# A change to a kernel

A Trainium2 kernel in Tile. Each change is traced through the code before it is run; then its result is given, and at the end why.

## The inputs

From the reference program:

~~~python
D_MODEL = 1024
BATCH = 1
SEQ = 1024
DEPTH = 1
DEC_BATCH = 8
DEC_SEQ = 1
PAST_LEN = 2048
PAGE_SIZE = 128
RET_HEADS = 4
RET_DK = 128
RET_DV = 256
RET_QK = RET_HEADS * RET_DK
RET_V = RET_HEADS * RET_DV
RET_CHUNK = 128
SWA_HEADS = 16
SWA_KV_HEADS = 4
SWA_GROUP = SWA_HEADS // SWA_KV_HEADS
SWA_HD = 64
SWA_Q = SWA_HEADS * SWA_HD
SWA_KV = SWA_KV_HEADS * SWA_HD
WINDOW = 128
SWA_BLOCK = WINDOW
ROPE_THETA = 10000.0
EPS = 1e-6
IN_WIDTH = 2 * RET_QK + 2 * RET_V + 2 * SWA_Q + 2 * SWA_KV + 2 * D_MODEL
kernel_name = 'retnet_swa_sink_gated_hybrid_step'
_drawn_inputs = setup_inputs
def setup_inputs(seed: int = 0) -> dict:
    key = jax.random.key(seed)
    ks = jax.random.split(key, 14)
    nrm = jax.random.normal
    f32 = jnp.float32
    swa_cache = min(WINDOW, PAST_LEN)
    return {
        'x_prompt': nrm(ks[0], (BATCH, SEQ, D_MODEL), f32),
        'x_sample': nrm(ks[1], (DEC_BATCH, DEC_SEQ, D_MODEL), f32),
        'state_ret': 0.05 * nrm(ks[2], (DEPTH, DEC_BATCH, RET_HEADS, RET_DK, RET_DV), f32),
        'cache_swa_k': nrm(ks[3], (DEPTH, DEC_BATCH, swa_cache, SWA_KV_HEADS, SWA_HD), f32),
        'cache_swa_v': nrm(ks[4], (DEPTH, DEC_BATCH, swa_cache, SWA_KV_HEADS, SWA_HD), f32),
        'norm_g': 1.0 + 0.02 * nrm(ks[5], (DEPTH, D_MODEL), f32),
        'w_in': nrm(ks[6], (DEPTH, D_MODEL, IN_WIDTH), f32) * D_MODEL ** -0.5,
        'ret_norm_g': 1.0 + 0.02 * nrm(ks[7], (DEPTH, RET_HEADS, RET_DV), f32),
        'swa_q_g': 1.0 + 0.02 * nrm(ks[8], (DEPTH, SWA_HD), f32),
        'swa_k_g': 1.0 + 0.02 * nrm(ks[9], (DEPTH, SWA_HD), f32),
        'swa_sinks': 0.5 * nrm(ks[10], (DEPTH, SWA_HEADS), f32),
        'w_br_ret': nrm(ks[11], (DEPTH, RET_V, D_MODEL), f32) * RET_V ** -0.5,
        'w_br_swa': nrm(ks[12], (DEPTH, SWA_Q, D_MODEL), f32) * SWA_Q ** -0.5,
        'w_out': nrm(ks[13], (DEPTH, D_MODEL, D_MODEL), f32) * D_MODEL ** -0.5,
    }
def setup_inputs(seed=0):
    import zlib
    import numpy as np
    out = dict(_drawn_inputs(seed))
    spreads = {}
    factors = {}
    for name, (base, spread) in spreads.items():
        noise = np.random.default_rng([zlib.crc32(name.encode()), seed]).standard_normal(out[name].shape)
        drawn = base * np.exp(spread * noise) if base else spread * noise
        out[name] = __import__('jax').numpy.asarray(drawn.astype(out[name].dtype))
    for name, factor in factors.items():
        out[name] = (out[name] * factor).astype(out[name].dtype)
    return out
~~~

## The kernel

This version passes the check below. Parts that the changes do not touch are left out, as marked.

~~~python
import numpy as np
import concourse.bacc as bacc
import concourse.bass as bass
import concourse.tile as tile
from concourse import mybir
from concourse.bass_utils import run_bass_kernel_spmd
from concourse.masks import make_identity
F32 = mybir.dt.float32
F32R = mybir.dt.float32r
U32 = mybir.dt.uint32
AF = mybir.ActivationFunctionType
ALU = mybir.AluOpType
AX = mybir.AxisListType
PSUM = bass.MemoryType.PSUM
DRAM = bass.MemoryType.DRAM
P = 128
D = 1024
SEQ = 1024
NS = 8
NT = SEQ // P
KT = D // P
TOK = SEQ + NS
NB = 3
BL = TOK // NB
RH, DK, DV = 4, 128, 256
SH, KVH, G, HD = 16, 4, 4, 64
WIN = 128
PAST = 2048
THETA = 10000.0
EPS = 1e-6
NEG = -1e30
OFF_RQ = 0
OFF_RK = OFF_RQ + RH * DK
OFF_RV = OFF_RK + RH * DK
OFF_RG = OFF_RV + RH * DV
OFF_SQ = OFF_RG + RH * DV
OFF_SK = OFF_SQ + SH * HD
OFF_SV = OFF_SK + KVH * HD
OFF_SG = OFF_SV + KVH * HD
OFF_MR = OFF_SG + SH * HD
OFF_MS = OFF_MR + D
MROW = 40
MLO = 32
KST = 64 + NS
QD = 32
NMISC = 8 + 8 + 2 + 2
RAW = 3
NA1 = 7
XQ = 4
XPOOL = (6,)
QAT = (1, 2, 4)
ROW = [2, 0, 0, 0, 2, 0, 0, 1]
FILL = [3, 2, 2, 2, 9, 9, 9, 4]
TAIL = [2, 4, 4, 5, 3, 5, 5, 2]
def rope_tables(d):
    inv = np.power(THETA, (-np.arange(0, d, 2, dtype=np.float32) / np.float32(d)).astype(np.float64)).astype(np.float32)
    pos = np.concatenate([np.arange(SEQ), np.full(P, PAST)]).astype(np.float32)
    ang = (pos[:, None] * inv[None, :]).astype(np.float32).astype(np.float64)
    return np.cos(ang).astype(np.float32), np.sin(ang).astype(np.float32)
def log_decay():
    e = (1.0 - 2.0 ** (-5.0 - np.arange(RH, dtype=np.float64))).astype(np.float32)
    return np.log(e.astype(np.float64)).astype(np.float32).astype(np.float64)
def shape_constants():
    c, s = rope_tables(DK)
    out = {}
    cols = SEQ + NS
    ct = np.concatenate([c[:cols].T, c[:cols].T], 0)
    st = np.concatenate([s[:cols].T, -s[:cols].T], 0)
    out["c_ropeT"] = np.stack([ct, st], 1)
    tm = np.concatenate([c, s], 1).reshape(NT + 1, P, 128)
    tm[NT] *= DK ** -0.5
    out["c_ropeK"] = tm.transpose(1, 0, 2)
    c2, s2 = rope_tables(HD)
    tm = np.concatenate([c2, s2], 1).reshape(NT + 1, P, HD)
    out["c_ropeS"] = tm.transpose(1, 0, 2)
    lg = log_decay()
    m = np.arange(P)[:, None]
    n = np.arange(P)[None, :]
    sc = DK ** -0.5
    out["c_maskT"] = np.stack([(n >= m) * np.exp(-(m + 1.0) * lg[h]) * sc for h in range(RH)], 1)
    i = np.arange(P)[:, None]
    j = np.arange(P)[None, :]
    out["c_band"] = (j > i) * 1.0
    misc = np.zeros((P, NMISC))
    for h in range(RH):
        misc[:, h] = np.exp((np.arange(P) + 1.0) * lg[h])
        misc[:, 4 + h] = np.exp((P - 1.0 - np.arange(P)) * lg[h]) * sc
    for r in (0, 32, 64):
        misc[r : r + 8, 8:16] = np.eye(8)
    for r in range(P):
        misc[r, 16 + r // HD] = 1.0
        if r % QD < 2 * G:
            misc[r, 18 + r % QD // G] = 1.0
    out["c_misc"] = misc
    return {k: np.ascontiguousarray(v.astype(np.float32)) for k, v in out.items()}
def br_unit(w, c):
    return ("T", ((w, c * P, P),), 0, KT)
def out_unit(half, j):
    return ("o", (("w_out", half * 512, 512),), 2 * j, 2)
def nop(us):
    pass
class Body:
    def __init__(self, tc, ins, outs):
        self.tc, self.nc = tc, tc.nc
        self.loaded = {}
        self.i, self.o = ins, outs
        self.n = 0
    def nm(self, s):
        self.n += 1
        return f"{s}_{self.n}"
    def t(self, pool, shape, tag, dt=F32, bufs=None):
        kw = {} if bufs is None else dict(bufs=bufs)
        return pool.tile(shape, dt, name=self.nm(tag), tag=tag, **kw)
    def copy_hi_lo(self, hi, lo, src, lo_eng):
        self.nc.scalar.activation(out=hi, in_=src, func=AF.Copy)
        lo_eng.tensor_tensor(out=lo, in0=src, in1=hi.bitcast(F32), op=ALU.subtract)
    def rstd(self, ss, n, width, scale, p=P):
        nc, pool = self.nc, self.sm
        ms = self.t(pool, [P, 5], "ms", bufs=4)
        rs = self.t(pool, [P, 5], "rs", bufs=4)
        nc.vector.tensor_scalar(out=ms[:p, :width], in0=ss, scalar1=1.0 / n, scalar2=EPS, op0=ALU.mult, op1=ALU.add)
        nc.gpsimd.tensor_tensor(out=rs[:p, :width], in0=ms[:p, :width], in1=self.nhalf[:p, :width], op=ALU.pow)
        return rs[:p, :width]
    def load_unit(self, spec):
# ... lines 125 to 132 left out
        for name, c0, w in segs:
            src = self.i[name] if name != "w_in" else self.i[name]
            nc.sync.dma_start(
                out=view(raw)[:, :, c : c + w],
# ... lines 137 to 142 left out
        return view(hi), view(lo)
    def run_steps(self, steps, look):
        pre = [u for u in self.loaded]
        units, last = list(pre), [-1] * len(pre)
        need = []
        steps = [x if len(x) == 3 else (*x, look) for x in steps]
        for idx, (us, fn, _) in enumerate(steps):
            ids = []
            for u in us:
                if u not in units:
                    units.append(u)
                    last.append(idx)
                ids.append(units.index(u))
                last[units.index(u)] = idx
            need.append(ids)
        loaded = [self.loaded[u] for u in pre]
        def live(idx):
            return sum(1 for j in range(len(loaded)) if last[j] >= idx)
        for idx, (us, fn, look) in enumerate(steps):
            top = max([max(n) for n in need[: idx + 1] if n], default=-1)
            while len(loaded) < len(units) and len(loaded) <= top + look and live(idx) < self.wbufs:
                loaded.append(self.load_unit(units[len(loaded)]))
            assert len(loaded) > max(need[idx], default=-1), "weight slots"
            fn([loaded[j] for j in need[idx]])
        self.loaded = {units[j]: loaded[j] for j in range(len(loaded)) if last[j] == len(steps) - 1 and j in need[-1] and steps[-1][1] is nop}
    def mm3(self, ps, a, b, start=True, stop=True):
        nc = self.nc
        nc.tensor.matmul(ps, a[0], b[0], start=start, stop=False)
        nc.tensor.matmul(ps, a[0], b[1], start=False, stop=False)
        nc.tensor.matmul(ps, a[1], b[0], start=False, stop=stop)
    def gemm_T(self, ps, unit, op, n0):
        nc = self.nc
        whi, wlo = unit
        cs = slice(n0, n0 + BL)
        for k in range(KT):
            hi, lo = op[k]
            nc.tensor.matmul(ps, whi[:, k, :], hi[:, cs], start=(k == 0), stop=False)
            nc.tensor.matmul(ps, whi[:, k, :], lo[:, cs], start=False, stop=False)
            nc.tensor.matmul(ps, wlo[:, k, :], hi[:, cs], start=False, stop=(k == KT - 1))
    def gemm_tok(self, ps, units, hi, lo, t):
        nc = self.nc
        k = 0
        a, b = t * P, (t + 1) * P
        for whi, wlo in units:
            for kk in range(whi.shape[1]):
                nc.tensor.matmul(ps, hi[:, k, a:b], whi[:, kk, :], start=(k == 0), stop=False)
                nc.tensor.matmul(ps, hi[:, k, a:b], wlo[:, kk, :], start=False, stop=False)
                nc.tensor.matmul(ps, lo[:, k, a:b], whi[:, kk, :], start=False, stop=(k == KT - 1))
                k += 1
    def gemm_rows(self, ps, units, st, out, n):
        nc = self.nc
        k = 0
        for whi, wlo in units:
            for kk in range(whi.shape[1]):
                nc.tensor.matmul(ps, st[:, k, :], whi[:, kk, :], start=(k == 0), stop=False)
                nc.tensor.matmul(ps, st[:, k, :], wlo[:, kk, :], start=False, stop=(k == KT - 1))
                k += 1
        tmp = self.t(self.sm, [NS, 512], "rowtmp", bufs=1)
        nc.scalar.activation(out=tmp[:, :n], in_=ps[MLO : MLO + NS, :n], func=AF.Copy)
        nc.vector.tensor_tensor(out=out, in0=ps[:NS, :n], in1=tmp[:, :n], op=ALU.add)
    def load_rows(self, tile, segs):
        c = 0
        for name, c0, w in segs:
            self.nc.sync.dma_start(out=tile[:, :, c : c + w], in_=self.i[name][0, :, c0 : c0 + w].rearrange("(k p) c -> p k c", p=P))
            c += w
    def quad_rows(self, ps, st, raw, out, n):
        nc = self.nc
        q = lambda j: slice(j * QD, j * QD + NS)
        for k in range(KT):
            j = k % 4
            nc.tensor.matmul(ps[q(j), :n], st[:, k, :], raw[:, k, :n], start=(k < 4), stop=(k >= 4), tile_position=(0, j * QD))
        nc.scalar.activation(out=out, in_=ps[q(0), :n], func=AF.Copy)
        for j in range(1, 4):
            nc.vector.tensor_tensor(out=out, in0=ps[q(j), :n], in1=out, op=ALU.add)
    def norm_h(self, t):
        nc = self.nc
        p = P if t < NT else NS
        cs = slice(t * P, t * P + p)
        if t == XQ:
            x = self.t(self.ap, [P, TOK], "qT", bufs=2)[:, :D]
        else:
            i = t - (t > XQ)
            if i % 2 == 0:
                self.xpair = self.t(self.gp, [P, 2, TOK], "oT", bufs=2)
            x = self.xpair[:, i % 2, :D]
        nc.sync.dma_start(out=x[:p], in_=self.i["x_prompt"][0, cs, :] if t < NT else self.i["x_sample"][:, 0, :])
        if t == 0:
            self.gb = self.t(self.ap, [P, D], "st", bufs=1)
            nc.sync.dma_start(out=self.gb[:], in_=self.i["norm_g"][0:1, :].broadcast_to([P, D]))
        if t < NT:
            junk = self.hhi[:, :, cs]
        else:
            junk = self.t(self.ap, [NS, NS, DK], "zk", F32R, bufs=1)[:]
        ss = self.t(self.sm, [P, 1], "ss", bufs=4)
        nc.scalar.activation(out=junk, in_=x[:p].rearrange("p (k c) -> p k c", k=KT), func=AF.Square, accum_out=ss[:p])
        r = self.rstd(ss[:p], D, 1, 1.0, p)
        if t in XPOOL:
            nc.gpsimd.tensor_tensor(out=x[:p], in0=x[:p], in1=self.gb[:p], op=ALU.mult)
            nc.scalar.activation(out=x[:p], in_=x[:p], func=AF.Copy, scale=r[:, 0:1])
        else:
            nc.vector.scalar_tensor_tensor(out=x[:p], in0=x[:p], scalar=r[:, 0:1], in1=self.gb[:p], op0=ALU.mult, op1=ALU.mult)
        for half in range(2):
            ps = self.t(self.ptr, [P, 4, P], "tr")
            for j in range(4):
                k = half * 4 + j
                nc.tensor.transpose(out=ps[:, j, :p], in_=x[:p, k * P : (k + 1) * P], identity=self.ident[:p, :p])
            ks = slice(half * 4, half * 4 + 4)
            self.copy_hi_lo(self.hhi[:, ks, cs], self.hlo[:, ks, cs], ps[:, :, :p], nc.vector)
            if t == NT:
                nc.scalar.activation(out=self.hs[:, ks, 0:NS], in_=ps[:, :, :p], func=AF.Copy)
                nc.vector.tensor_copy(out=self.hx[:, ks, :], in_=ps[:, :, :p])
                nc.vector.tensor_copy(out=self.hs[:, ks, MLO : MLO + NS], in_=self.hlo[:, ks, cs].bitcast(F32))
    def gate_block(self, unit, kt, nb, oT, i):
        nc = self.nc
        ps = self.t(self.pacc, [P, 512], "acc")
        n0 = nb * BL
        self.gemm_T(ps[:, :BL], unit, self.hT, n0)
        tg = self.t(self.gp, [P, BL], "tg", bufs=3)
        nc.scalar.activation(out=tg[:], in_=ps[:, :BL], func=AF.Tanh, scale=0.5)
        nc.vector.scalar_tensor_tensor(out=tg[:], in0=tg[:], scalar=1.0, in1=ps[:, :BL], op0=ALU.add, op1=ALU.mult)
        sl = oT[:, i, n0 : n0 + BL]
        nc.gpsimd.tensor_tensor(out=sl, in0=sl, in1=tg[:], op=ALU.mult)
        if nb == NB - 1:
            self.stored = nc.sync.dma_start(out=self.d_o[kt], in_=oT[:, i, :])
    def mg_block(self, unit, c, nb):
        nc = self.nc
        ps = self.t(self.pacc, [P, 512], "acc")
        n0 = nb * BL
        self.gemm_T(ps[:, :BL], unit, self.hT, n0)
        tg = self.t(self.gp, [P, BL], "tg", bufs=3)
        nc.scalar.activation(out=tg[:], in_=ps[:, :BL], func=AF.Tanh, scale=0.5)
        nc.scalar.dma_start(out=self.d_t[c][:, n0 : n0 + BL], in_=tg[:])
    def ret_q(self, unit, qT, nb):
        nc = self.nc
        n0 = nb * BL
        cs = slice(n0, n0 + BL)
        ps = self.t(self.pacc, [P, 512], "acc")
        self.gemm_T(ps[:, :BL], unit, self.hT, n0)
        u = self.t(self.ap, [P, BL], "ropeu", bufs=1)
        nc.vector.tensor_tensor(out=qT[:, cs], in0=ps[:, :BL], in1=self.ropeT[:, 0, cs], op=ALU.mult)
        nc.vector.tensor_tensor(out=u[0:64], in0=ps[64:128, :BL], in1=self.ropeT[64:128, 1, cs], op=ALU.mult)
        nc.vector.tensor_tensor(out=u[64:128], in0=ps[0:64, :BL], in1=self.ropeT[0:64, 1, cs], op=ALU.mult)
        nc.gpsimd.tensor_tensor(out=qT[:, cs], in0=qT[:, cs], in1=u[:], op=ALU.add)
    def rope_k(self, kr, src, t, p=P):
        nc = self.nc
        u = self.t(self.ap, [P, DK], "ku", bufs=2)
        cos = self.ropeK[:p, t, 0:64].unsqueeze(1).broadcast_to([p, 2, 64])
        nc.vector.tensor_tensor(out=kr.rearrange("p (a b) -> p a b", a=2), in0=src.rearrange("p (a b) -> p a b", a=2), in1=cos, op=ALU.mult)
        nc.vector.tensor_tensor(out=u[:p, 0:64], in0=src[:, 64:128], in1=self.ropeK[:p, t, 64:128], op=ALU.mult)
        nc.vector.tensor_tensor(out=u[:p, 64:128], in0=src[:, 0:64], in1=self.ropeK[:p, t, 64:128], op=ALU.mult)
        nc.vector.tensor_tensor(out=kr[:, 0:64], in0=kr[:, 0:64], in1=u[:p, 0:64], op=ALU.subtract)
        nc.vector.tensor_tensor(out=kr[:, 64:128], in0=kr[:, 64:128], in1=u[:p, 64:128], op=ALU.add)
    def head_norm(self, po, p, c, oT, cols):
        nc = self.nc
        junk = self.t(self.ap, [P, DV], "junk", bufs=1)
        ss = self.t(self.sm, [P, 1], "ss", bufs=4)
        nc.scalar.activation(out=junk[:p], in_=po, func=AF.Square, scale=c, accum_out=ss[:p])
        r = self.rstd(ss[:p], DV, 1, 1.0, p)
        if not isinstance(c, float):
            f = self.t(self.sm, [P, 1], "fsc", bufs=4)
            nc.vector.tensor_tensor(out=f[:p], in0=r, in1=c, op=ALU.mult)
            r = f[:p]
        on = self.t(self.ap, [P, DV], "on", bufs=1)
        nc.scalar.activation(out=on[:p], in_=po, func=AF.Copy, scale=r)
        yield
        pt = self.t(self.ptr, [P, 512], "tr")
        for i in range(2):
            nc.tensor.transpose(out=pt[:, i * P : i * P + p], in_=on[:p, i * P : (i + 1) * P], identity=self.ident[:p, :p])
        if cols is not None:
            nc.vector.tensor_copy(out=oT[:, :, cols], in_=pt[:, : 2 * P].rearrange("p (i n) -> p i n", i=2)[:, :, :p])
        else:
            for i in range(2):
                nc.vector.tensor_copy(
                    out=oT[:, i, SEQ:TOK].rearrange("p (r b) -> p r b", r=2),
                    in_=pt[:, i * P : (i + 1) * P].rearrange("p (b r) -> p r b", r=QD)[:, 0:2, :])
    def ret_tile(self, h, t, units, qT, st, oT):
        nc = self.nc
        acc = self.t(self.pacc, [P, 512], "acc")
        self.gemm_tok(acc[:, :384], units, self.hhi, self.hlo, t)
        kr = self.t(self.ap, [P, DK], "kr", bufs=2)
        self.rope_k(kr[:], acc[:, :DK], t)
        vhi = self.t(self.ap, [P, DV], "vhi", F32R, bufs=3)
        vlo = self.t(self.ap, [P, DV], "vlo", F32R, bufs=3)
        self.copy_hi_lo(vhi[:], vlo[:], acc[:, DK:384], nc.vector)
        khi = self.t(self.ap, [P, P], "khi", F32R, bufs=2)
        klo = self.t(self.ap, [P, P], "klo", F32R, bufs=2)
        dec = self.misc[:, 4 + h : 5 + h]
        nc.scalar.activation(out=khi[:], in_=kr[:], func=AF.Copy, scale=dec)
        nc.vector.scalar_tensor_tensor(out=klo[:], in0=kr[:], scalar=dec, in1=khi[:].bitcast(F32), op0=ALU.mult, op1=ALU.subtract)
        q = qT[:, t * P : (t + 1) * P]
        yield
        pt = self.t(self.ptr, [P, 512], "tr")
        nc.tensor.transpose(out=pt[:, :P], in_=kr[:], identity=self.ident[:])
        kT = self.t(self.ap, [P, P], "kT", bufs=2)
        nc.scalar.activation(out=kT[:], in_=pt[:, :P], func=AF.Copy)
        if t > 0:
            qhi = self.t(self.ap, [P, P], "qhi", F32R, bufs=2)
            qlo = self.t(self.ap, [P, P], "qlo", F32R, bufs=2)
            self.copy_hi_lo(qhi[:], qlo[:], q, nc.gpsimd)
        yield
        sd = self.t(self.pav, [P, 512], "av")
        dS, sc = sd[:, :DV], sd[:, DV : DV + P]
        nc.tensor.matmul(sc, kT[:], q, start=True, stop=True)
        self.mm3(dS, (khi[:], klo[:]), (vhi[:], vlo[:]))
        pm = self.t(self.ap, [P, P], "pm", bufs=1)
        phi = self.t(self.ap, [P, P], "phi", F32R, bufs=2)
        plo = self.t(self.ap, [P, P], "plo", F32R, bufs=2)
        nc.vector.tensor_tensor(out=pm[:], in0=sc, in1=self.maskT[:, h, :], op=ALU.mult)
        self.copy_hi_lo(phi[:], plo[:], pm[:], nc.vector)
        po = self.t(self.psc, [P, 512], "sc")
        S = st["S"]
        if t > 0:
            self.mm3(po[:, :DV], (qhi[:], qlo[:]), st["Sp"], stop=False)
            nc.vector.scalar_tensor_tensor(out=S[:], in0=S[:], scalar=self.g128[h], in1=dS, op0=ALU.mult, op1=ALU.add)
        else:
            nc.vector.tensor_copy(out=S[:], in_=dS)
        if t < NT - 1:
            Shi = self.t(self.ap, [P, DV], "Shi", F32R, bufs=1)
            Slo = self.t(self.ap, [P, DV], "Slo", F32R, bufs=1)
            self.copy_hi_lo(Shi[:], Slo[:], S[:], nc.vector)
            st["Sp"] = (Shi[:], Slo[:])
        yield
        self.mm3(po[:, :DV], (phi[:], plo[:]), (vhi[:], vlo[:]), start=(t == 0))
        if t == NT - 1:
            nc.sync.dma_start(out=self.o["rp"][0, 0, h], in_=S[:])
        yield from self.head_norm(po[:, :DV], P, self.misc[:, h : h + 1], oT, slice(t * P, (t + 1) * P))
    def ret_rows(self, h, units, qT, oT):
        nc = self.nc
        acc = self.t(self.pacc, [P, 512], "acc")
        kv = self.t(self.ap, [NS, 384], "rkv", bufs=1)
        self.quad_rows(acc, self.hx, self.rraw, kv[:], 384)
        kr = self.t(self.ap, [P, DK], "kr", bufs=2)
        self.rope_k(kr[:NS], kv[:, :DK], NT, NS)
        kst, vst = self.kst, self.vst
        v = kv[:, DK:384]
        for r in (0, 64):
            nc.scalar.activation(out=kst[r : r + NS], in_=kr[:NS], func=AF.Copy)
        nc.vector.tensor_tensor(out=kst[32 : 32 + NS], in0=kr[:NS], in1=kst[:NS].bitcast(F32), op=ALU.subtract)
        for r in (0, 32):
            nc.scalar.activation(out=vst[r : r + NS], in_=v, func=AF.Copy)
        nc.vector.tensor_tensor(out=vst[64 : 64 + NS], in0=v, in1=vst[:NS].bitcast(F32), op=ALU.subtract)
        zk = self.t(self.ap, [KST, NS, DK], "zk", F32R, bufs=1)
        nc.vector.tensor_tensor(
            out=zk[:],
            in0=kst[:].bitcast(F32).unsqueeze(1).broadcast_to([KST, NS, DK]),
            in1=self.misc[:KST, 8:16].unsqueeze(2).broadcast_to([KST, NS, DK]),
            op=ALU.mult,
        )
        H = NS // 2
        po = None
        for half in range(2):
            bs = slice(half * H, half * H + H)
            st = self.t(self.ap, [P, H, DV], "st", bufs=1)
            nc.sync.dma_start(out=st[:], in_=self.i["state_ret"][0, bs, h].rearrange("b d e -> d b e"))
            yield
            for j in range(0, H, 2):
                ps = self.t(self.psc, [P, 512], "sc")
                for i in range(2):
                    nc.tensor.matmul(ps[:, i * DV : (i + 1) * DV], zk[:, half * H + j + i, :], vst[:], start=True, stop=True)
                sl = st[:, j : j + 2, :].rearrange("p a b -> p (a b)")
                nc.vector.scalar_tensor_tensor(out=sl, in0=sl, scalar=self.g1[h], in1=ps[:], op0=ALU.mult, op1=ALU.add)
            yield
            if half == 0:
                for i in range(2):
                    nc.vector.tensor_copy(out=self.zq[:, i, :, i : i + 1], in_=qT[:, SEQ + i * H : SEQ + (i + 1) * H].unsqueeze(2))
                osum = self.t(self.ap, [P, DV], "osum", bufs=1)
            po = self.t(self.pav, [P, 512], "av")
            for b in range(H):
                qd = slice(b * QD, (b + 1) * QD)
                nc.tensor.matmul(po[qd, :DV], self.zq[:, half, b, :], st[:, b, :], start=True, stop=True, tile_position=(0, b * QD))
            nc.sync.dma_start(out=self.o["rs"][0, bs, h].rearrange("b d e -> d b e"), in_=st[:])
            if half == 0:
                nc.scalar.activation(out=osum[:], in_=po[:, :DV], func=AF.Copy)
            else:
                nc.vector.tensor_tensor(out=osum[:], in0=osum[:], in1=po[:, :DV], op=ALU.add)
        yield from self.head_norm(osum[:], P, 1.0, oT, None)
    def rope_s(self, dst, src, A, B, nh, t, p=P):
        nc = self.nc
        u = self.t(self.ap, [P, 4, HD], "su", bufs=2)
        s3 = src.rearrange("p (a b) -> p a b", a=nh)
        bc = lambda x, w: x.unsqueeze(1).broadcast_to([p, nh, w])
        nc.vector.tensor_tensor(out=dst, in0=s3, in1=bc(A[:p, t, :], HD), op=ALU.mult)
        nc.vector.tensor_tensor(out=u[:p, :nh, 0:32], in0=s3[:, :, 32:64], in1=bc(B[:p, t, 0:32], 32), op=ALU.mult)
        nc.vector.tensor_tensor(out=u[:p, :nh, 32:64], in0=s3[:, :, 0:32], in1=bc(B[:p, t, 32:64], 32), op=ALU.mult)
        return u
    def swa_rope(self, src, t, p=P):
        nc = self.nc
        sq = self.t(self.ap, [P, 320], "ssq", bufs=1)
        nc.scalar.activation(out=sq[:p], in_=src[:, 0:320], func=AF.Square)
        ss = self.t(self.sm, [P, 5], "ss5", bufs=2)
        nc.vector.tensor_reduce(out=ss[:p], in_=sq[:p].rearrange("p (a b) -> p a b", a=5), axis=AX.X, op=ALU.add)
        rs = self.rstd(ss[:p], HD, 5, 1.0, p)
        qr = self.t(self.ap, [P, G, HD], "qr", bufs=2)
        u = self.rope_s(qr[:p], src[:, 0:256], self.Aq, self.Bq, G, t, p)
        nc.vector.tensor_tensor(out=qr[:p], in0=qr[:p], in1=u[:p], op=ALU.add)
        kr = self.t(self.ap, [P, 1, HD], "skr", bufs=2)
        u = self.rope_s(kr[:p], src[:, 256:320], self.Ak, self.Bk, 1, t, p)
        nc.vector.tensor_tensor(out=kr[:p], in0=kr[:p], in1=u[:p, 0:1], op=ALU.add)
        kd = self.t(self.ap, [P, 2, HD], "kd", bufs=2)
        nc.vector.tensor_scalar(out=kd[:p], in0=kr[:p].broadcast_to([p, 2, HD]), scalar1=rs[:, 4:5], scalar2=None, op0=ALU.mult)
        return qr, kd, rs
    def softmax_tail(self, s, src, scale, mx, nsink, sink, p, nh):
# ... lines 445 to 456 left out
        nc.vector.tensor_tensor(out=s[:p], in0=s[:p], in1=r[:p, :nh].unsqueeze(2).broadcast_to([p, nh, P]), op=ALU.mult)
    def swa_tile(self, g, t, units, st, oT):
        nc = self.nc
        acc = self.t(self.pacc, [P, 512], "acc")
        self.gemm_tok(acc[:, :384], units, self.hhi, self.hlo, t)
        qr, kd, rs = self.swa_rope(acc[:, :384], t)
        vv = self.t(self.ap, [P, 2, HD], "vv", F32R, bufs=4)
        self.copy_hi_lo(vv[:, 0, :], vv[:, 1, :], acc[:, 320:384], nc.vector)
        if t == NT - 1:
            vf = self.t(self.ap, [P, HD], "vf", bufs=1)
            nc.scalar.activation(out=vf[:], in_=acc[:, 320:384], func=AF.Copy)
            nc.sync.dma_start(out=self.o["kp"][0, 0, :, g, :], in_=kd[:, 0, :])
            nc.sync.dma_start(out=self.o["vp"][0, 0, :, g, :], in_=vf[:])
# ... lines 470 to 515 left out
        if t:
            hp, lp = new("pHp"), new("pLp")
            for dst, src, sign in ((hp, hi, 1), (lp, lo, 1), (hi, hi, -1), (lo, lo, -1)):
                nc.gpsimd.affine_select(
                    out=big(dst), in_=big(src).bitcast(F32), compare_op=ALU.is_ge, fill=0.0,
                    base=-1 if sign > 0 else 0, pattern=[[0, G], [-sign, P]], channel_multiplier=sign)
            hc, lc = hi, lo
# ... lines 523 to 537 left out
    def swa_rows(self, g, units, oT):
        nc = self.nc
        gs = slice(g * HD, (g + 1) * HD)
        K, V = self.cK[:, :, gs], self.cV[:, :, gs]
        acc = self.t(self.pacc, [P, 512], "acc")
        kv = self.t(self.ap, [NS, 384], "rkv", bufs=1)
        self.gemm_rows(acc[:MROW, :384], units, self.hs, kv[:], 384)
        qr, kd, rs = self.swa_rope(kv[:], NT, NS)
        nc.sync.dma_start(out=K[0:1], in_=kd[:NS, 0, :])
        nc.sync.dma_start(out=V[0:1], in_=kv[:, 320:384])
        nc.sync.dma_start(out=self.o["ks"][0, :, P - 1, g, :], in_=kd[:NS, 0, :])
        nc.sync.dma_start(out=self.o["vs"][0, :, P - 1, g, :], in_=kv[:, 320:384])
        qn = self.t(self.ap, [NS, G, 2, HD], "rbig", bufs=1)
        for j in range(G):
# ... lines 552 to 598 left out
    def swa_tables(self):
# ... lines 600 to 603 left out
        for nm, mul in (("swa_q_g", HD ** -0.5), ("swa_k_g", None)):
# ... lines 605 to 610 left out
            A = self.t(self.ap, [P, NT + 1, HD], "A" + nm, bufs=1)
            B = self.t(self.ap, [P, NT + 1, HD], "B" + nm, bufs=1)
# ... lines 613 to 620 left out
    def build(self):
# ... lines 622 to 625 left out
        with tc.tile_pool(name="const", bufs=1, reuse_waits="tile") as cp, tc.tile_pool(name="sm", bufs=2, reuse_waits="tile") as sm, \
                tc.tile_pool(name="dram", bufs=1, space=DRAM) as dp:
# ... lines 628 to 635 left out
            self.misc = self.t(cp, [P, NMISC], "misc")
            rng = self.t(cp, [P, KT], "rng")
            self.rng = rng
            self.scales = [rng[:, k : k + 1] for k in range(KT)] + [0.5] * KT
            self.wbufs = 6
            with tc.tile_pool(name="w", bufs=1, reuse_waits="tile") as self.wp:
                with tc.tile_pool(name="gate", bufs=1, reuse_waits="tile") as self.gp:
                    self.phase1()
                self.phase23()
    def phase1(self):
        nc, tc = self.nc, self.tc
        with tc.tile_pool(name="h", bufs=1, reuse_waits="tile") as hp:
            self.hhi = self.t(hp, [P, KT, TOK], "hhi", F32R)
            self.hlo = self.t(hp, [P, KT, TOK], "hlo", F32R)
            self.hs = self.t(hp, [P, KT, MROW], "hs", F32R)
            self.hx = self.t(hp, [P, KT, NS], "hx")
            nc.vector.memset(self.hs[:].bitcast(F32), 0.0)
            self.hT = [(self.hhi[:, k, :], self.hlo[:, k, :]) for k in range(KT)]
            with tc.tile_pool(name="pacc", bufs=3, space=PSUM, reuse_waits="tile") as self.pacc, \
                    tc.tile_pool(name="ptr", bufs=2, space=PSUM, reuse_waits="tile") as self.ptr, \
                    tc.tile_pool(name="psc", bufs=2, space=PSUM, reuse_waits="tile") as self.psc, \
                    tc.tile_pool(name="pav", bufs=1, space=PSUM, reuse_waits="tile") as self.pav:
                self.groups()
    def groups(self):
        nc = self.nc
        tch = lambda c: ("T", (("w_in", c, P),), 0, KT)
        def slabs(cols):
            return [("K", tuple(("w_in", c, w) for c, w in cols), 2 * j, 2) for j in range(4)]
        mg = [([tch(OFF_MR + c * P)], (lambda us, c=c, nb=nb: self.mg_block(us[0], c, nb))) for c in range(16) for nb in range(NB)]
        steps = []
        self.apctx = None
        def use(name):
            if self.apctx is not None:
                self.apctx.__exit__(None, None, None)
            self.apctx = self.tc.tile_pool(name=name, bufs=1, side="right", reuse_waits="tile") if name else None
            if name:
                self.ap = self.apctx.__enter__()
        def gates(gi, st):
            for i in range(2):
                kt = 2 * gi + i
                col = (OFF_RG + kt * P) if gi < 4 else (OFF_SG + (kt - 8) * P)
                for nb in range(NB):
                    yield ([tch(col)], (lambda us, kt=kt, nb=nb, i=i: self.gate_block(us[0], kt, nb, st["o"], i)))
        def first(us, mk):
            box = {}
            def fn(u):
                box["g"] = mk(u)
                next(box["g"])
            more = lambda u: next(box["g"], None)
            return (us, fn), ([], more)
        kv = slabs([(OFF_RK, DK), (OFF_RV, DV)])
        qu = tch(OFF_RQ)
        def begin(us):
            use("ret")
            self.ropeT = self.t(self.ap, [P, 2, TOK], "ropeT")
            self.ropeK = self.t(self.ap, [P, NT + 1, 128], "ropeK")
            self.maskT = self.t(self.ap, [P, RH, P], "maskT")
            self.kst = self.t(self.ap, [KST, DK], "kst", F32R)
            self.vst = self.t(self.ap, [KST, DV], "vst", F32R)
            nc.gpsimd.memset(self.kst[:].bitcast(F32), 0.0)
            nc.gpsimd.memset(self.vst[:].bitcast(F32), 0.0)
            self.zq = self.t(self.ap, [P, 2, NS // 2, QD], "zq", bufs=1)
            nc.gpsimd.memset(self.zq[:], 0.0)
        def rope_block(nb):
            def fn(us):
                cs = slice(nb * BL, (nb + 1) * BL)
                nc.sync.dma_start(out=self.ropeT[:, :, cs], in_=self.i["c_ropeT"][:, :, cs])
            return ([], fn, 0)
        def shift(us):
            with self.tc.issue_after(self.stored.ins):
                for o, name in (("ks", "cache_swa_k"), ("vs", "cache_swa_v")):
                    nc.sync.dma_start(
                        out=self.o[o][0, :, : P - 1].rearrange("b k g d -> b (k g d)"),
                        in_=self.i[name][0, :, 1:].rearrange("b k g d -> b (k g d)"),
                    )
        def tables(us):
            nc.sync.dma_start(out=self.ropeK[:], in_=self.i["c_ropeK"][:])
            nc.sync.dma_start(out=self.misc[:], in_=self.i["c_misc"][:])
            nc.sync.dma_start(out=self.maskT[:], in_=self.i["c_maskT"][:])
        x = lambda t: ([], lambda us: self.norm_h(t), 0)
        w = lambda u: ([u], nop, 0)
        steps += [([], begin, 0), x(0), w(kv[0]), x(1), w(kv[1]), x(2), w(kv[2]), w(kv[3]), w(qu), ([], tables, 0), x(3),
                  x(4), x(5), rope_block(0), x(6), x(7), x(8), rope_block(1), rope_block(2)]
        prev = []
        pipe = []
        counts = FILL
        def put(*xs):
            steps.extend(x for x in xs if x is not None)
        for gi in range(8):
            ret = gi < 4
            st = {"v": None}
            nmg = counts[gi]
            fill = [mg.pop(0) for _ in range(min(nmg, len(mg)))]
            fill = fill[:2] + prev + fill[2:]
            if ret:
                h = gi
                def setup(us, h=h, st=st):
                    st["o"] = self.t(self.gp, [P, 2, TOK], "oT", bufs=2)
                    st["q"] = self.t(self.ap, [P, TOK], "qT", bufs=2)
                    st["S"] = self.t(self.ap, [P, DV], "S", bufs=2)
                    self.rraw = self.t(self.ap, [P, KT, 384], "rraw", bufs=1)
                    self.load_rows(self.rraw, [("w_in", OFF_RK + h * DK, DK), ("w_in", OFF_RV + h * DV, DV)])
                put(([], setup))
                qs = [([tch(OFF_RQ + h * DK)], lambda us, st=st, nb=nb: self.ret_q(us[0], st["q"], nb)) for nb in range(NB)]
                if h:
                    put(*qs)
                kv = slabs([(OFF_RK + h * DK, DK), (OFF_RV + h * DV, DV)])
                mk = lambda u, t, h=h, st=st: self.ret_tile(h, t, u, st["q"], st, st["o"])
                mkr = lambda u, h=h, st=st: self.ret_rows(h, u, st["q"], st["o"])
            else:
                g = gi - 4
                def setup(us, g=g, st=st):
                    if g == 0:
                        use("swa")
                        self.swa_consts()
                    st["o"] = self.t(self.gp, [P, 2, TOK], "oT", bufs=2)
                put(([], setup))
                kv = slabs([(OFF_SQ + g * G * HD, G * HD), (OFF_SK + g * HD, HD), (OFF_SV + g * HD, HD)])
                mk = lambda u, t, g=g, st=st: self.swa_tile(g, t, u, st, st["o"])
                mkr = lambda u, g=g, st=st: self.swa_rows(g, u, st["o"])
            rows = None
            nf = len(fill)
            nm = max(nf - TAIL[gi], 0)
            fills = [fill[nm * j // (NT - 1) : nm * (j + 1) // (NT - 1)] for j in range(NT - 1)] + [fill[nm:]]
            extra = {3: 3, 7: 2}.get(gi, 0)
            for t in range(NT + extra):
                f = fills[t] if t < NT else []
                if t < NT:
                    one, more = first(kv, lambda u, t=t, mk=mk: mk(u, t))
                    put(one)
                else:
                    more = None
                if gi == 0 and t in QAT:
                    put(qs[QAT.index(t)])
                if t == ROW[gi]:
                    r1, rmore = first(kv, mkr)
                    put(r1)
                elif t > ROW[gi]:
                    put(rmore)
                p1 = pipe[-1] if len(pipe) > 0 else None
                p2 = pipe[-2] if len(pipe) > 1 else None
                p3 = pipe[-3] if len(pipe) > 2 else None
                if ret:
                    put(p1, p2, p3, *f, p1)
                else:
                    put(p1, p2, p1, *f[:1])
                    put(p2, *f[1:])
                pipe.append(more)
            if extra:
                pipe = []
            if gi == 1:
                put(([], shift))
            prev = list(gates(gi, st))
        def open_a(us):
            use(None)
            self.pA1 = self.tc.tile_pool(name="opA1", bufs=1, side="right", reuse_waits="tile")
            pool = self.pA1.__enter__()
            self.opA = []
            for k in range(0, NA1, 2):
                st = self.t(self.gp, [P, 2, TOK], "oT", bufs=2)
                for i in range(min(2, NA1 - k)):
                    nc.sync.dma_start(out=st[:, i, :], in_=self.d_o[k + i])
                    self.opA.append(self.split_op(pool, f"opA{k + i}", st[:, i, :], k + i))
        steps.append(([], open_a))
        steps += prev + mg
        steps.append(([br_unit("w_br_ret", 0), br_unit("w_br_ret", 1)], nop))
        self.run_steps(steps, 2)
    def swa_consts(self):
        nc, ap = self.nc, self.ap
        self.cK = self.t(ap, [P, NS, KVH * HD], "cK")
        self.cV = self.t(ap, [P, NS, KVH * HD], "cV")
        self.swa_tables()
        nc.sync.dma_start(out=self.rng[:], in_=self.i["ret_norm_g"][0].rearrange("h (i p) -> p (h i)", p=P))
        nc.vector.tensor_scalar(out=self.rng[:], in0=self.rng[:], scalar1=0.5, scalar2=None, op0=ALU.mult)
        self.after = self.t(ap, [P, P], "band")
        nc.sync.dma_start(out=self.after[:], in_=self.i["c_band"][:])
        self.neg = self.t(ap, [P, P], "neg")
        nc.gpsimd.memset(self.neg[:], NEG)
        self.sink = self.t(ap, [P, SH], "sink")
        nc.sync.dma_start(out=self.sink[:], in_=self.i["swa_sinks"][0:1, :].broadcast_to([P, SH]))
        self.nsink = self.t(ap, [P, SH], "nsink")
        nc.vector.tensor_scalar(out=self.nsink[:], in0=self.sink[:], scalar1=-1.0, scalar2=None, op0=ALU.mult)
        self.sinkr = self.t(ap, [P, KVH], "sinkr")
        nc.gpsimd.memset(self.sinkr[:], 0.0)
        for b in range(NS):
            r = b // 2 * QD + b % 2 * G
            nc.sync.dma_start(out=self.sinkr[r : r + G, :], in_=self.i["swa_sinks"][0].rearrange("(g j) -> j g", g=KVH))
        self.zq2 = self.t(ap, [P, NS // 2, QD], "zq2", bufs=1)
        nc.gpsimd.memset(self.zq2[:], 0.0)
        self.nsinkr = self.t(ap, [P, KVH], "nsinkr")
        nc.vector.tensor_scalar(out=self.nsinkr[:], in0=self.sinkr[:], scalar1=-1.0, scalar2=None, op0=ALU.mult)
        for dst, name in ((self.cK, "cache_swa_k"), (self.cV, "cache_swa_v")):
            nc.sync.dma_start(out=dst[:], in_=self.i[name][0].rearrange("b k g d -> k b (g d)"))
    def split_op(self, pool, tag, src, kt):
        nc = self.nc
        hi = self.t(pool, [P, TOK], tag + "h", F32R)
        lo = self.t(pool, [P, TOK], tag + "l", F32R)
        sc = self.scales[kt]
        nc.scalar.activation(out=hi[:], in_=src, func=AF.Copy, scale=sc)
        nc.vector.scalar_tensor_tensor(out=lo[:], in0=src, scalar=sc, in1=hi[:].bitcast(F32), op0=ALU.mult, op1=ALU.subtract)
        return hi, lo
    def load_op(self, pool, tag, kt):
        st = self.t(self.stg, [P, TOK], "st", bufs=2)
        self.nc.sync.dma_start(out=st[:], in_=self.d_o[kt])
        return self.split_op(pool, tag, st[:], kt)
    def phase23(self):
        nc, tc = self.nc, self.tc
        with tc.tile_pool(name="stg", bufs=1, reuse_waits="tile") as self.stg, tc.tile_pool(name="pacc2", bufs=8, space=PSUM, reuse_waits="tile") as self.pacc:
            pBc = tc.tile_pool(name="opB", bufs=1, reuse_waits="tile")
            pB = pBc.__enter__()
            with tc.tile_pool(name="opA2", bufs=1, side="right", reuse_waits="tile") as pA2:
                opA = self.opA + [self.load_op(pA2, f"opA{k}", k) for k in range(NA1, KT)]
                opB = [self.load_op(pB, f"opB{k}", 8 + k) for k in range(KT)]
                steps = []
                for c in range(KT):
                    for nb in range(NB):
                        steps.append(([br_unit("w_br_ret", c)], lambda us, c=c, nb=nb: self.br_r(us[0], c, nb, opA)))
                steps.append(([br_unit("w_br_swa", 0), br_unit("w_br_swa", 1)], nop))
                self.run_steps(steps, 2)
            self.pA1.__exit__(None, None, None)
            with tc.tile_pool(name="mrg", bufs=1, side="right", reuse_waits="tile") as pM:
                self.mhi = self.t(pM, [P, KT, TOK], "mhi", F32R)
                self.mlo = self.t(pM, [P, KT, TOK], "mlo", F32R)
                self.ms = self.t(pM, [P, KT, NS], "ms")
                steps = []
                for c in range(KT):
                    for nb in range(NB):
                        steps.append(([br_unit("w_br_swa", c)], lambda us, c=c, nb=nb: self.br_s(us[0], c, nb, opB)))
                steps.append((([out_unit(0, j) for j in range(4)]), nop))
                self.run_steps(steps, 2)
                pBc.__exit__(None, None, None)
                steps = []
                with tc.tile_pool(name="fin", bufs=1, reuse_waits="tile") as self.fin:
                    for half in range(2):
                        us = [out_unit(half, j) for j in range(4)]
                        order = list(range(NT + 1)) if half == 0 else [NT] + list(range(NT))
                        for t in order:
                            steps.append((us, lambda u, half=half, t=t: self.out_tile(u, half, t)))
                    raws = [self.t(self.fin, [P, KT, 512], "rawo", bufs=2) for half in range(2)]
                    def fetch(us):
                        for half in range(2):
                            self.load_rows(raws[half], [("w_out", half * 512, 512)])
                    self.raws = raws
                    steps.insert(3, ([], fetch))
                    self.run_steps(steps, 4)
    def br_r(self, unit, c, nb, op):
        nc = self.nc
        n0 = nb * BL
        ps = self.t(self.pacc, [P, 512], "acc2")
        self.gemm_T(ps[:, :BL], unit, op, n0)
        tt = self.t(self.stg, [P, BL], "tt", bufs=2)
        nc.sync.dma_start(out=tt[:], in_=self.d_t[c][:, n0 : n0 + BL])
        nc.vector.scalar_tensor_tensor(out=tt[:], in0=tt[:], scalar=1.0, in1=ps[:, :BL], op0=ALU.add, op1=ALU.mult)
        nc.sync.dma_start(out=self.d_m[c][:, n0 : n0 + BL], in_=tt[:])
    def br_s(self, unit, c, nb, op):
# ... lines 891 to 903 left out
        if nb == NB - 1:
            nc.vector.tensor_scalar(out=self.ms[:, c, :], in0=tt[:, BL - NS :], scalar1=0.5, scalar2=None, op0=ALU.mult)
    def out_tile(self, units, half, t):
        nc = self.nc
        cs = slice(half * 512, half * 512 + 512)
# ... lines 909 to 914 left out
        if t < NT:
            self.gemm_tok(ps[:], units, self.mhi, self.mlo, t)
            nc.vector.tensor_tensor(out=x[:], in0=ps[:], in1=x[:], op=ALU.add)
        else:
            y = self.t(self.fin, [NS, 512], "y", bufs=2)
            self.quad_rows(ps, self.ms, self.raws[half], y[:], 512)
            nc.vector.tensor_tensor(out=x[:p], in0=x[:p], in1=y[:], op=ALU.add)
        nc.sync.dma_start(out=yo, in_=x[:p])
OUTS = [
    ("yp", (1, SEQ, D)),
    ("ys", (NS, 1, D)),
    ("rp", (1, 1, RH, DK, DV)),
    ("rs", (1, NS, RH, DK, DV)),
    ("kp", (1, 1, WIN, KVH, HD)),
    ("vp", (1, 1, WIN, KVH, HD)),
# ... lines 930 to 932 left out
def kernel(**inputs):
# ... lines 934 to 937 left out
    for k, a in arrays.items():
        ins[k] = nc.dram_tensor("in_" + k, a.shape, mybir.dt.from_np(a.dtype), kind="ExternalInput").ap()
        feed["in_" + k] = a
    outs = {k: nc.dram_tensor("out_" + k, s, F32, kind="ExternalOutput").ap() for k, s in OUTS}
# ... lines 942 to 946 left out
~~~

## The check

Each version is built for the chip and then run in the instruction-level simulator with its race detector on. The run must end, and the outputs must be finite and agree with the reference within bounds. A version can fail by a data race, a semaphore race, a deadlock, NaN or inf, wrong values, a read of memory that it has not written, or a refusal by the build. The simulator fills memory that was never written with NaN and refuses most reads of bytes that still belong to an earlier tile. Tile gives a tile its slot at its first write; tiles of one tag take their slots in the order in which the code first writes them, while other ready work may be reordered; a deadlock over slots is found when the kernel is built. The race detector takes semaphore waits and drains, with what follows from them, as order. Queue order serves between TensorE's matmuls and transposes, except in the row-tile case below; on another engine it does not order a compute instruction's write after an earlier compute instruction's read, whatever the distance. It also counts as data races, when nothing orders them, two engines on one PSUM bank and 32-partition quadrant, reads included; two matmuls from different row tiles of one tiling mode into one bank and quadrant; and two Pool instructions in which different Q7 cores both read or both write the same 16 partitions, the cores being counted from each operand's start partition. A wait on an engine's compute instruction covers its earlier compute instructions. Most reads of SBUF or PSUM bytes last written under another tensor's name are refused, padding included.

## Change 1, to the kernel above

~~~diff
--- before.py
+++ after.py
@@ -49,7 +49,7 @@
 XQ = 4
 XPOOL = (6,)
 QAT = (1, 2, 4)
-ROW = [2, 0, 0, 0, 2, 0, 0, 1]
+ROW = [4, 0, 0, 0, 2, 0, 0, 1]
 FILL = [3, 2, 2, 2, 9, 9, 9, 4]
 TAIL = [2, 4, 4, 5, 3, 5, 5, 2]
 def rope_tables(d):
@@ -733,9 +733,12 @@
                     st["o"] = self.t(self.gp, [P, 2, TOK], "oT", bufs=2)
                     st["q"] = self.t(self.ap, [P, TOK], "qT", bufs=2)
                     st["S"] = self.t(self.ap, [P, DV], "S", bufs=2)
+                def fetch(us, h=h):
                     self.rraw = self.t(self.ap, [P, KT, 384], "rraw", bufs=1)
                     self.load_rows(self.rraw, [("w_in", OFF_RK + h * DK, DK), ("w_in", OFF_RV + h * DV, DV)])
                 put(([], setup))
+                if h:
+                    put(([], fetch))
                 qs = [([tch(OFF_RQ + h * DK)], lambda us, st=st, nb=nb: self.ret_q(us[0], st["q"], nb)) for nb in range(NB)]
                 if h:
                     put(*qs)
@@ -765,6 +768,8 @@
                     put(one)
                 else:
                     more = None
+                if gi == 0 and t == 2:
+                    put(([], fetch))
                 if gi == 0 and t in QAT:
                     put(qs[QAT.index(t)])
                 if t == ROW[gi]:
@@ -781,6 +786,8 @@
                     put(p1, p2, p1, *f[:1])
                     put(p2, *f[1:])
                 pipe.append(more)
+            if gi == 0:
+                put(rmore, rmore)
             if extra:
                 pipe = []
             if gi == 1:
~~~

### Trace

1. Hunks in order.
   - `ROW[0]` goes from 2 to 4, so group 0's `ret_rows` starts at t=4.
   - The `rraw` tile (tag "rraw", bufs=1, [128, 8, 384]) and its loads move from `setup` to a new `fetch`.
   - `fetch` is put right after `setup` for h≥1.
   - For gi=0, `fetch` is put at t=2.
   - After group 0's tile loop, `put(rmore, rmore)` adds two steps, which touch, among others, tags "av", "osum", "junk", "on", "tr" and `oT`.

2. Is `rraw` written before it is read? In group 0, `fetch` runs at t=2 and sets `self.rraw`; `quad_rows(acc, self.hx, self.rraw, ...)` is traced at t=4. The default `h=h` binds 0. Group 1's `fetch` comes after that read, so the single slot frees. `self.load_rows(self.rraw, ...)` fills all 384 columns (128+256). Closed.

3. Are there enough `next` calls? `ret_rows` yields twice per half, plus once in `head_norm`: 5 yields, hence 6 segments. r1 at t=4 runs segment 1; `elif t > ROW[gi]` at t=5, 6, 7 runs 2, 3, 4; the two added steps run 5 and 6. All six run, and before group 0's gates, which are queued in group 1. The count agrees with the old one (t=2, then t=3..7).

4. Are the decode columns of `qT` ready? BL is 1032/3=344, so block 2 covers 688..1031. `qs[2]` is put at t=4, before r1, and `self.zq` is filled from `qT[:, SEQ...]` in segment 3, at t=6. Closed by `put(qs[QAT.index(t)])`.

5. Tag "kr", bufs=2: at t=4 the rows' kr follows the kr of tiles 3 and 4. It needs tile 3's slot, freed by tile 3's transpose in the later p1. That transpose's "tr" tile comes after no "tr" tile of the rows, since segment 1 uses none. Other ready work can go ahead, so nothing circles.

6. Where do tiles stand at the added steps? `ret_tile` has segments: 1 in `one`, 2 and 3 by the two p1 calls at t+1, 4 by p2 at t+2 (it writes "on" in `head_norm`, then yields), 5 by p3 at t+3 (it transposes "on"). At t=7 the pipe holds tiles 0..6, so p1 is tile 6, p2 tile 5, p3 tile 4. Thus t=7 traces, after tile 7 segment 1: rows segment 4, tile 6 segment 2, tile 5 segment 4 (on5 written), tile 4 segment 5 (on4 transposed), fills, tile 6 segment 3. Tile 5 segment 5 waits until gi=1, t=0.

7. Added step one, segment 5: the second `po`, the `osum` add, then `head_norm`: `on = self.t(self.ap, [P, DV], "on", bufs=1)`. The only slot belongs to on5. It is released once both of tile 5's `nc.tensor.transpose(... in_=on[:p, ...])` have read it, and those lie in tile 5 segment 5, later in the code.

8. Can tile 5's transposes be moved ahead? They write `pt = self.t(self.ptr, [P, 512], "tr")`. Added step two, segment 6, makes the rows' own "tr" tile, earlier in the code than tile 5's. Tiles of one tag are first written in code order, so tile 5's pt follows the rows' pt. The first write of the rows' pt is a transpose that reads the rows' "on". The chain is then:
   - rows' on waits for on5's release;
   - on5's release waits for tile 5's transposes;
   - tile 5's pt waits for the rows' pt to be first written;
   - the rows' pt waits for the rows' on.
   This is a cycle. The second "tr" buffer does not break it, since it is first-write order that holds tile 5's pt back.

9. Was the old schedule different here? With ROW 2, segment 5 fell at t=6 and segment 6 at t=7. At t=6, p3 put tile 3's transposes between them, so pt3 came before the rows' pt in the "tr" order, and on3 was released first. on4, traced in p2 at t=6, waited for the rows' on, whose transposes at t=7 preceded tile 4's p3. No cycle there. In group 1 (ROW 0) segments 5 and 6 fall at t=4 and t=5, again with a p3 between. The two back-to-back rmore steps remove that gap.

10. Remaining places: "av" (bufs=1) is fully read within tile 6 segment 3 before the rows' `po`; "osum" and "st" are used by no tile of the pipeline. `kst`, `vst` and `zk` are rewritten by group 1 only after their reads in group 0, by tracked dependencies. Weight units for r1 are `kv`, still live for tile 7. `load_unit` and `build` are partly left out and do not bear on the cycle.

11. Weighing: data order, counts and operands all close. The "on"/"tr" cycle of step 8 follows from slot rules on every schedule and would be met when the kernel is built. A deadlock is forecast.

Verdict before the run: it deadlocks (chance of passing: 4 in 100).

### Result

The version deadlocked.

~~~text
DeadlockException: Deadlock detected!
Tile st_429_1703 (needed by I-1704, InstDMACopy from kernel.py::396) is waiting for a slot of tag 'st' of pool 'ret' (bufs=1); all of that tag's slots are held by st_376_1493.
Tile on_337_1288 (needed by I-1289, InstActivation from kernel.py::306) is waiting for a slot of tag 'on' of pool 'ret' (bufs=1); all of that tag's slots are held by on_319_1192.
Tile whi_571_2251 (needed by I-2254, InstActivation from kernel.py::141) is waiting for a slot of tag 'whi' of pool 'w' (bufs=6); all of that tag's slots are held by whi_306_1158, whi_344_1302, whi_353_1399, whi_356_1406, whi_359_1413, whi_362_1419.
Tile wraw_609_2441 (needed by I-2444, InstDMACopy from kernel.py::135) is waiting for a slot of tag 'wraw' of pool 'w' (bufs=3); all of that tag's slots are held by wraw_570_2250, wraw_573_2256, wraw_589_2318.
Tile rraw_874_3576 (needed by I-3577, InstDMACopy from kernel.py::206) is waiting for a slot of tag 'rraw' of pool 'ret' (bufs=1); all of that tag's slots are held by rraw_608_2438.
Tile qhi_492_1933 (needed by I-1935, InstActivation from kernel.py::115) is waiting for a slot of tag 'qhi' of pool 'ret' (bufs=2); all of that tag's slots are held by qhi_432_1709, qhi_459_1803.
Tile kr_373_1478 (needed by I-1480, InstTensorTensor from kernel.py::290) is waiting for a slot of tag 'kr' of pool 'ret' (bufs=2); all of that tag's slots are held by kr_299_1142, kr_365_1449.
Tile acc_468_1825 (needed by I-1826, InstMatmult from kernel.py::179) is waiting for a slot of tag 'acc' of pool 'pacc' (bufs=3); all of that tag's slots are held by acc_393_1537, acc_420_1653, acc_448_1751.
If the tiles on a line above must be live at the same time, raise bufs= for their tag or give some of them another tag.
  line 949, in kernel: with tile.TileContext(nc, schedule_with_timeline_sim=True) as tc:
~~~

## Trying a fix

Steps 7 and 8 found this fault. `on_337` is the `on` of group 0's `ret_rows`, `on_319` that of tile 5, and pool `ret` has one slot for them. The remaining waits listed come later in the code. Tile 5's last segment has to precede the two added `rmore` steps.

~~~diff
--- before.py
+++ after.py
@@ -788,5 +788,5 @@
                 pipe.append(more)
             if gi == 0:
-                put(rmore, rmore)
+                put(pipe[-3], rmore, rmore)
             if extra:
                 pipe = []
~~~

After the loop `pipe[-3]` is tile 5, so its transposes are traced before the rows' `on` and "tr" tiles, and the slot is released first. Tile 6 writes its `on` in group 1, after the rows' transposes. The repeated call for tile 5 at t=0 of group 1 is harmless, since `next` has the default None. Remaining risk: a second fault hidden by this one, around "kr" at t=4 or the later `rraw` load; neither shows a cycle. Chance of passing: 88 in 100.

The patched version passed the check.

The run confirms that tile 5's transposes, traced before the rows' `on`, end the deadlock, and that the later `rraw` load and rows at t=4 pass; the patched version was not run on a chip. It cures the fault for the check, keeps the change, and leaves p3 of group 1 at t=0 empty. From the code, `put(rmore, pipe[-3], rmore)` would likely serve as well.

## Why change 1 failed

The rule is Tile's: a slot is taken at the first write, and tiles of one tag are first written in code order. A one-slot tile whose last reader is traced after the waiting tile is safe only if that reader needs nothing that itself waits for that tile. With `ROW[0]` at 2, tile 3's transposes were traced between rows segments 5 and 6, ahead of the rows' "tr" tile. That the "tr" order closes the cycle follows from the code; no printed line names it.

On a chip. The build stops while the instructions are being ordered, so no program exists and nothing reaches a chip.

The trace in hindsight. Steps 6 to 8 decided it, and step 9's account of the earlier schedule holds. The "tr" edge of step 8 was an inference, since the message lists no "tr" tile; the pass with tile 5's transposes moved ahead of both added steps agrees with it. So does the first kernel, where tile 3's transposes came after the rows' `on` but before the rows' "tr" tile, and which passed. The failing version never reached the data questions of steps 2 to 4. The patched version leaves the lines of steps 2 and 4 as they were and keeps both added `rmore` steps, and it passed.

To carry over. When generator segments are moved, list for each tag whose slots are all held at that point which tile must give up its slot. If the last reader of that tile is traced later, check that it does not need a tile of another tag whose turn comes after a tile of that tag that itself depends on the waiting tile.
